# A change to a kernel

A Trainium2 kernel in Tile. Each change is traced through the code before it is run; then its result is given, and at the end why.

## The inputs

From the reference program:

~~~python
D_MODEL = 1024
BATCH = 1
SEQ = 512
DEPTH = 1
HEAD_DIM = 64
D_ATTN = D_MODEL // 2
D_RWKV = D_MODEL - D_ATTN
N_Q_HEADS = D_ATTN // HEAD_DIM
N_KV_HEADS = max(1, N_Q_HEADS // 4)
Q_PER_KV = N_Q_HEADS // N_KV_HEADS
D_KV = N_KV_HEADS * HEAD_DIM
WINDOW = 128
BLOCK = 128
N_BUCKETS = 32
MAX_DISTANCE = 128
N_RWKV_HEADS = D_RWKV // HEAD_DIM
LORA_DECAY = 64
LORA_ICLR = 64
LORA_GATE = 128
RWKV_COLS = 3 * D_RWKV + LORA_DECAY + LORA_ICLR + LORA_GATE
RWKV_SPLITS = (D_RWKV, 2 * D_RWKV, 3 * D_RWKV, 3 * D_RWKV + LORA_DECAY, 3 * D_RWKV + LORA_DECAY + LORA_ICLR)
D_IN = D_ATTN + 2 * D_KV + RWKV_COLS
D_FF = 4 * D_MODEL
CONV_WIDTH = 3
NORM_EPS = 1e-6
GN_EPS = 64e-5
NEG_INF = -1e30
DEPTH_2 = 2
ROT_DIM = HEAD_DIM // 4
ROPE_THETA = 500000.0
Q_BLOCK = 128
EPS = 1e-6
FOX_HEADS = D_MODEL // (2 * HEAD_DIM)
FOX_WIDTH = FOX_HEADS * HEAD_DIM
FOX_FGATE_BIAS = 3.0
DIFF_V_DIM = 2 * HEAD_DIM
DIFF_HEADS = D_MODEL // (2 * DIFF_V_DIM)
DSA_NOPE = HEAD_DIM - ROT_DIM
def setup_inputs(seed=0):
    out = dict(first_inputs(seed))
    for name, value in second_inputs(seed + 1).items():
        if name != "x":
            out[name + "_2"] = value
    return out
def setup_inputs(seed=0):
    import zlib
    import numpy as np
    out = dict(_drawn_inputs(seed))
    spreads = {}
    factors = {'norm_mix_post': 2.691,
     'norm_ffn_pre': 2.943,
     'norm_ffn_post': 3.988,
     'sinks': 4.297,
     'ln_x_g': 3.039,
     'attn_norm_2': 3.798,
     'ffn_norm_2': 4.288,
     'final_norm_2': 2.848,
     'ev_fgate_b_2': 5.496,
     'ev_lambda_q1_2': 3.653,
     'ev_lambda_k1_2': 2.684,
     'ev_subln_2': 7.25,
     'od_kv_norm_2': 8.0,
     'ffn_conv_b_2': 4.213}
    for name, (base, spread) in spreads.items():
        noise = np.random.default_rng([zlib.crc32(name.encode()), seed]).standard_normal(out[name].shape)
        drawn = base * np.exp(spread * noise) if base else spread * noise
        out[name] = __import__('jax').numpy.asarray(drawn.astype(out[name].dtype))
    for name, factor in factors.items():
        out[name] = (out[name] * factor).astype(out[name].dtype)
    return out
~~~

## The kernel

This version passes the check below. Parts that the changes do not touch are left out, as marked.

~~~python
import math
from contextlib import ExitStack, contextmanager
import numpy as np
import concourse.bass as bass
import concourse.tile as tile
from concourse import mybir
from concourse._compat import with_exitstack
F32 = mybir.dt.float32
F32R = mybir.dt.float32r
BF16 = mybir.dt.bfloat16
I32 = mybir.dt.int32
AF = mybir.ActivationFunctionType
OP = mybir.AluOpType
AX = mybir.AxisListType
PSUM = bass.MemoryType.PSUM
DRAM = bass.MemoryType.DRAM
P = 128
S = 512
D = 1024
NB = 4
HD = 64
NEG = -1e30
GONE = -3e38
KAPPA = math.exp(-0.5)
ROT = 16
INV_FREQ = np.array([1.0, 0.1939227432012558, 0.03760603070259094, 0.007292664609849453,
                     0.0014142135623842478, 0.00027424818836152554, 5.3182957344688475e-05,
                     1.0313385246263351e-05], np.float32)
TWO_PI_PARTS = (6.25, 0.033203125, -1.8e-05)
# ... lines 30 to 32 left out
F2 = {"z": 4, "za": 2, "zu": 2, "u": 3, "gh": 13, "gl": 13, "acc": 8}
M2 = {"ot": 7, "cT": 4, "aq": 2, "ak": 2, "avt": 2, "p": 4, "pT": 3, "PT": 4, "on": 2, "pre": 2}
M3 = {"ot": 4, "pre": 2, "rtmp": 1, "isc": 3, "irl": 2, "selb": 3, "kf": 4, "vd": 4, "PT": 3,
      "sq": 1, "sk": 1, "svt": 2, "e": 4, "sg": 2, "sc": 2, "cq": 4, "w3": 3}
GLOBAL = {"x": 8, "hh": 8, "hl": 8, "nsq": 2, "bc": 1}
PV = {}
def _pv_layout():
    at = 0
    for name, n in (("n_mix_pre", 8), ("n_mix_post", 8), ("n_ffn_pre", 8), ("n_ffn_post", 8), ("shift", 14),
                    ("w0", 4), ("a0", 4), ("k_k", 4), ("k_a", 4), ("r_k", 4), ("ln_g", 4), ("ln_b", 4),
                    ("attn_n0", 8), ("attn_n1", 8), ("ffn_n0", 8), ("ffn_n1", 8), ("final", 8),
                    ("subln", 1), ("kvn", 1), ("cw1", 256), ("cw2", 176), ("cw3", 176)):
        PV[name] = at
        at += n
    return at
NPV = _pv_layout()
class K:
    def __init__(self, tc, ctx, dbg):
        self.tc, self.nc, self.dbg = tc, tc.nc, dbg or {}
        self.c = ctx.enter_context(tc.tile_pool(name="cst", bufs=1))
        self.xp = ctx.enter_context(tc.tile_pool(name="xp", bufs=1))
        self.w = ctx.enter_context(tc.tile_pool(name="w", bufs=1))
        self.ps = ctx.enter_context(tc.tile_pool(name="ps", bufs=1, space=PSUM))
        self.dr = ctx.enter_context(tc.tile_pool(name="dr", bufs=1, space=DRAM))
        self.n = 0
    @contextmanager
    def phase(self, name, bufs, **banks):
        with self.tc.tile_pool(name=name, bufs=1) as self.t, self.tc.tile_pool(name="ps" + name, bufs=1, space=PSUM) as self.pp:
            self.bufs = bufs
            self.pbufs = banks or dict(qx=1, s=2, tr=2, o=1)
            self.nq = 0
            yield
    def slot(self, name, shape=(P, S), dt=F32, tag=None):
        self.n += 1
        tag = tag or name
        if tag in GLOBAL:
            return self.xp.tile(list(shape), dt, name=f"{name}_{self.n}", tag=tag, bufs=GLOBAL[tag])
        return self.t.tile(list(shape), dt, name=f"{name}_{self.n}", tag=tag, bufs=self.bufs.get(tag, 1))
    def small(self, name, n, dt=F32):
        self.n += 1
        return self.t.tile([P, n], dt, name=f"{name}_{self.n}", tag="s_" + name, bufs=self.bufs.get("s_" + name, 2))
    def pt(self, tag, bufs, shape=(P, S), dt=F32):
        self.n += 1
        return (self.ps if tag == "q" else self.pp).tile(list(shape), dt, name=f"{tag}_{self.n}", tag=tag, bufs=bufs)
    def psq(self):
        self.nq += 1
        if "qx" in self.pbufs and self.nq % 3 == 0:
            return self.pt("qx", self.pbufs["qx"])
        return self.pt("q", 2)
    def pss(self):
        return self.pt("s", self.pbufs["s"])
    def pstr(self, tag="tr"):
        return self.pt(tag, self.pbufs[tag])
    def pso(self):
        return self.pt("o", self.pbufs["o"])
    def const(self, name, ap, dt=F32):
        t = self.c.tile(list(ap.shape), ap.dtype, name=name)
        self.nc.sync.dma_start(t, ap)
        if dt != ap.dtype:
            u = self.c.tile(list(ap.shape), dt, name=name + "c")
            self.nc.vector.tensor_copy(u, t)
            return u
        return t
    def dump(self, name, ap):
        if name in self.dbg:
            self.nc.sync.dma_start(self.dbg[name], ap)
    def split(self, x, name):
        nc = self.nc
        hi, lo = self.slot(name + "h", dt=F32R), self.slot(name + "l", dt=F32R)
        nc.scalar.activation(hi, x, AF.Copy)
        nc.vector.tensor_tensor(lo, x, hi.bitcast(F32), op=OP.subtract)
        return hi, lo
    def rsqrt(self, v, n):
        nc = self.nc
        i, y, h, t = self.small("ri", n, I32), self.small("ry", n), self.small("rh", n), self.small("rt", n)
        nc.vector.tensor_scalar(i, v.bitcast(I32), 1, None, op0=OP.logical_shift_right)
        nc.vector.tensor_scalar(y.bitcast(I32), i, -1, 0x5F3759DF, op0=OP.mult, op1=OP.add)
        nc.vector.tensor_scalar(h, v, -0.5, None, op0=OP.mult)
        for _ in range(3):
            nc.vector.tensor_tensor(t, y, y, op=OP.mult)
            nc.vector.tensor_tensor(t, t, h, op=OP.mult)
            nc.vector.scalar_tensor_tensor(y, t, 1.5, y, op0=OP.add, op1=OP.mult)
        return y
    def bcast_rows(self, y, ptag="tr"):
        q = self.pstr(ptag)
        for b in range(y.shape[1]):
            self.nc.tensor.transpose(q[:, b * P:(b + 1) * P], y[:, b:b + 1].to_broadcast([P, P]), self.ident)
        return q
    def inv_rms(self, xs, eps, ptag="tr", cols=(0, S)):
# ... lines 122 to 124 left out
        nb = w // P
        ss = self.pstr(ptag)
        acc = None
        sqs = []
# ... lines 129 to 145 left out
    def scaled_tiles(self):
        return [(self.slot("hh", dt=F32R), self.slot("hl", dt=F32R)) for _ in range(8)]
    def scale(self, x, t, gm, cols=(0, S)):
        nc = self.nc
        c0, c1 = cols
        hi, lo = (u[:, c0:c1] for u in t)
        nc.scalar.activation(hi, x[:, c0:c1], AF.Identity, scale=gm)
        nc.vector.scalar_tensor_tensor(lo, x[:, c0:c1], gm, hi.bitcast(F32), op0=OP.mult, op1=OP.subtract)
    def scaled(self, xs, g):
        out = self.scaled_tiles()
        for m, x in enumerate(xs):
            self.scale(x, out[m], self.pv[:, g + m:g + m + 1])
        return out
    def rstd(self, xs, ptag="tr"):
        q = self.inv_rms(xs, 1e-6, ptag)
        bc = self.slot("bc")
        self.nc.scalar.activation(bc, q, AF.Copy)
        return bc
    def stream(self, ap):
        return Stream(self, ap)
    def dense(self, q, st, rhs, first=True, last=True, cols=(0, S), ws=None):
        nc = self.nc
        c0, c1 = cols
        n = len(rhs)
        for k, (xh, xl) in enumerate(rhs):
            wh, wl = ws[k] if ws else st.take()
            xh, xl, o = xh[:, c0:c1], xl[:, c0:c1], q[:, c0:c1]
            nc.tensor.matmul(o, wh, xh, start=(first and k == 0), stop=False)
            nc.tensor.matmul(o, wh, xl, start=False, stop=False)
            nc.tensor.matmul(o, wl, xh, start=False, stop=(last and k == n - 1))
    def proj(self, st, rhs):
        if st.ready:
            return st.ready.pop(0)
        q = self.psq()
        self.dense(q, st, rhs)
        return q
# ... lines 182 to 194 left out
    def to_rows(self, x, name, ptag="tr"):
        nc = self.nc
        q = self.pstr(ptag)
        for b in range(NB):
            nc.tensor.transpose(q[:, b * P:(b + 1) * P], x[:, b * P:(b + 1) * P], self.ident)
        o = self.slot(name)
        nc.scalar.activation(o, q, AF.Copy)
        return o
    def ffn(self, x, h, up, down, cw, nf, chunks, act, done, first=((0, S),), parts=((0, S),), after=None):
# ... lines 204 to 207 left out
        for ci, (f0, f1) in enumerate(chunks):
            g = []
            for f in range(f0, f1):
                z = []
                for part in range(2):
# ... lines 213 to 217 left out
                    nc.vector.tensor_tensor(v, q, bc, op=OP.mult)
                    nc.scalar.activation(y, v, AF.Identity, bias=col(3), scale=col(2))
                    nc.vector.scalar_tensor_tensor(y[:, 1:], v[:, :S - 1], col(1), y[:, 1:], op0=OP.mult, op1=OP.add)
                    nc.vector.scalar_tensor_tensor(y[:, 2:], v[:, :S - 2], col(0), y[:, 2:], op0=OP.mult, op1=OP.add)
# ... lines 222 to 250 left out
class Stream:
    def __init__(self, k, ap):
        self.k, self.ap, self.i, self.cur, self.ready, self.raw, self.units = k, ap, 0, None, [], None, []
    def fetch(self):
        k = self.k
        k.n += 1
        raw = k.w.tile([P, 8, P], F32, name=f"raw_{k.n}", tag="raw", bufs=3)
        k.nc.sync.dma_start(raw, self.ap[self.i // 8 + len(self.units)])
        self.raw = raw
    def take(self):
        k, nc = self.k, self.k.nc
        r = self.i % 8
        if r == 0:
            self.cur = self.units.pop(0) if self.units else self.unit()
        self.i += 1
        return self.cur[0][:, r], self.cur[1][:, r]
    def prepare(self, n):
        for _ in range(n):
            self.units.append(self.unit())
    def unit(self):
        k, nc = self.k, self.k.nc
        if self.raw is None:
            self.fetch()
        raw, self.raw = self.raw, None
        hi = k.w.tile([P, 8, P], F32R, name=f"wh_{k.n}", tag="wh", bufs=2)
        lo = k.w.tile([P, 8, P], F32R, name=f"wl_{k.n}", tag="wl", bufs=2)
        nc.scalar.activation(hi, raw, AF.Copy)
        nc.vector.tensor_tensor(lo, raw, hi.bitcast(F32), op=OP.subtract)
        return hi, lo
HALVES = ((0, S // 2), (S // 2, S))
def post_add(k, x, y, g, eps, cols, h, g2, ptag="tr"):
    nc = k.nc
    bc = k.inv_rms(y, eps, ptag, (0, cols[1] - cols[0]))
    def apply():
        for m in range(8):
            yc, xc = y[m], x[m][:, cols[0]:cols[1]]
            nc.vector.scalar_tensor_tensor(yc, yc, k.pv[:, g + m:g + m + 1], bc, op0=OP.mult, op1=OP.mult)
            (nc.vector if m == 0 else nc.gpsimd).tensor_tensor(xc, xc, yc, op=OP.add)
            k.scale(x[m], h[m], k.pv[:, g2 + m:g2 + m + 1], cols)
    return apply
M1 = {"u": 2, "rkv": 5, "bon": 2, "aab": 2, "vt": 2, "bht": 2, "kht": 2, "ar": 2, "RT": 1, "rq": 2, "rwo": 2,
      "sws": 2, "swp": 2, "swq": 4, "F": 2, "ST": 3, "s_hw0": 1, "s_om": 1, "s_ha0": 1, "s_hka": 1, "s_pc": 2}
def first_block(k, I):
# ... lines 294 to 300 left out
        def done(m, q, acc, cols):
            nc.vector.tensor_tensor(acc, acc, q, op=OP.add)
            if cols == HALVES[0]:
                y.append([acc])
            else:
                y[m].append(acc)
        def after(cols):
            i = HALVES.index(cols)
            if i == 0:
                h2.extend(k.scaled_tiles())
            else:
                st2.append(k.stream(I["ev_w_in"]))
            return post_add(k, x, [t[i] for t in y], PV["n_ffn_post"], 1e-6, cols, h2, PV["attn_n0"])
# ... lines 314 to 318 left out
def load_x(k, I):
    x = []
    for m in range(8):
        t = k.slot("x")
        k.nc.sync.dma_start(t, I["x"][:, m])
        x.append(t)
    return x
def first_mixer(k, I):
    nc = k.nc
    pv = k.pv
    C = 64
    def pcol(name, i):
        return pv[:, PV[name] + i:PV[name] + i + 1]
# ... lines 332 to 356 left out
    nc.sync.dma_start(tinit, I["c_tinit"])
    msk = k.slot("msk", (P, 2, C))
    nc.sync.dma_start(msk, I["c_rw"])
    oT, SW = {}, {}
    def swa_proj():
        SW["k"] = evac(k, k.proj(st, h), "swk", hbc)
        v = evac(k, k.proj(st, h), "u", hbc)
        SW["v"] = k.to_rows(v, "swv", "a")
        for j in range(4):
            SW["q", j] = evac(k, k.proj(st, h), "swq", hbc, 0.125)
    def swa_table():
        oh, rb = k.slot("sws"), k.small("rb", 8)
        nc.scalar.dma_start(oh[:32, :384], I["c_onehot"])
        nc.scalar.dma_start(rb[:32], I["rel_bias"])
        q = k.pstr("a")
        nc.tensor.matmul(q[:8, :384], rb[:32, :8], oh[:32, :384], start=True, stop=True)
        wm = k.slot("sws")
        nc.scalar.dma_start(wm[:8, :384], I["c_win"])
        vec = k.slot("swp")
        nc.vector.tensor_tensor(vec[:8, :384], q[:8, :384], wm[:8, :384], op=OP.add)
        scr = k.dr.tile([8, 384], F32, name="relscr")
        nc.scalar.dma_start(scr, vec[:8, :384])
        J = k.slot("J", (P, P))
        nc.scalar.dma_start(J, I["c_rev"])
        sk = k.small("sink", 8)
        nc.scalar.dma_start(sk, I["sinks"].partition_broadcast(P))
        SW.update(sink=sk, J=J, scr=scr)
    def shifted(i, name):
        q = k.proj(st, h)
        u = k.slot("u")
        nc.vector.tensor_tensor(u, q, hbc, op=OP.mult)
        y = k.slot(name)
        nc.scalar.activation(y, u, AF.Identity, scale=om[:, i:i + 1])
        nc.vector.scalar_tensor_tensor(y[:, 1:], u[:, :S - 1], pcol("shift", i), y[:, 1:], op0=OP.mult, op1=OP.add)
        return y
    swa_table()
    z = shifted(12, "z")
    nc.scalar.activation(z[0:64], z[0:64], AF.Tanh)
    sg = shifted(13, "sg")
    nc.scalar.activation(sg, sg, AF.Tanh, scale=0.5)
    nc.vector.tensor_scalar(sg, sg, 0.5, 0.5, op0=OP.mult, op1=OP.add)
    R = {}
    def chunks(t):
        return t.rearrange("p (c t) -> p c t", t=C)
    def stage_a(j):
        r, kt, v = shifted(j, "rkv"), shifted(4 + j, "rkv"), shifted(8 + j, "rkv")
        q = k.pss()
        nc.tensor.matmul(q, lora[0:64, j * P:(j + 1) * P], z[0:64], start=True, stop=True)
        ld = k.slot("ld")
        nc.scalar.activation(ld, q, AF.Tanh, bias=hw0[:, j:j + 1], scale=0.5)
        nc.vector.tensor_scalar(ld, ld, -0.5 * KAPPA, -0.5 * KAPPA, op0=OP.mult, op1=OP.add)
        cs = k.slot("cs")
        nc.vector.tensor_tensor_scan(cs, reset, ld, 0.0, op0=OP.mult, op1=OP.add)
        q = k.pss()
        nc.tensor.matmul(q, lora[64:128, j * P:(j + 1) * P], z[64:128], start=True, stop=True)
        th = k.slot("th")
        nc.scalar.activation(th, q, AF.Tanh, bias=ha0[:, j:j + 1], scale=0.5)
        dec, inv = k.slot("dec"), ld
        nc.scalar.activation(dec, cs, AF.Exp)
        nc.scalar.activation(inv, cs, AF.Exp, scale=-1.0)
        kk, sq = k.slot("kk"), k.slot("ksq")
        nc.vector.tensor_scalar(kk, kt, pcol("k_k", j), None, op0=OP.mult)
        nc.scalar.activation(sq, kk, AF.Square)
        n2 = k.pss()
        for b in range(NB):
            nc.tensor.matmul(n2[:, 2 * b:2 * b + 2], sq[:, b * P:(b + 1) * P], blk1[:, P:P + 2], start=True, stop=True)
        nv = k.small("nv", 8)
        nc.vector.tensor_scalar(nv, n2[:, :8], 1e-24, None, op0=OP.max)
        y = k.rsqrt(nv, 8)
        wide = k.slot("kti", (P, 8, 64))
        nc.vector.tensor_copy(wide, y[:, :, None].to_broadcast([P, 8, 64]))
        bc = k.pss()
        for b in range(NB):
            nc.tensor.transpose(bc[:, b * P:(b + 1) * P], wide[:, 2 * b:2 * b + 2].rearrange("p a b -> p (a b)"), k.ident)
        nc.vector.tensor_tensor(kk, kk, bc, op=OP.mult)
        kk3, dec3 = chunks(kk), chunks(dec)
        ar = k.slot("ar", (P, 8, 2, C))
        at3, rt = ar[:, :, 0], ar[:, :, 1]
        nc.vector.scalar_tensor_tensor(at3[:, :, 1:], kk3[:, :, 1:], -1.0, dec3[:, :, :C - 1], op0=OP.mult, op1=OP.mult)
        nc.vector.tensor_scalar(at3[:, :, 0:1], kk3[:, :, 0:1], -1.0, None, op0=OP.mult)
        nc.gpsimd.tensor_tensor(rt, chunks(r), dec3, op=OP.mult)
        t1 = k.slot("t1")
        nc.vector.tensor_scalar(t1, th, hka[:, j:j + 1], hka[:, 4 + j:5 + j], op0=OP.mult, op1=OP.add)
        nc.vector.scalar_tensor_tensor(kt, t1, 1.0, kt, op0=OP.add, op1=OP.mult)
        nc.vector.tensor_scalar(th, th, 0.5, 0.5, op0=OP.mult, op1=OP.add)
        bt, kti = sq, k.slot("kti")
        nc.gpsimd.tensor_tensor(bt, kk, th, op=OP.mult)
        nc.vector.tensor_tensor(bt, bt, inv, op=OP.mult)
        nc.vector.tensor_tensor(kti, kt, inv, op=OP.mult)
        rk = t1
        nc.vector.scalar_tensor_tensor(rk, r, pcol("r_k", j), kt, op0=OP.mult, op1=OP.mult)
        q = k.pss()
        nc.tensor.matmul(q, blk1[:, :P], rk, start=True, stop=True)
        bon = k.slot("bon")
        nc.vector.tensor_tensor(bon, v, q, op=OP.mult)
        last = dec3[:, :, C - 1:C].to_broadcast([P, 8, C])
        bh, kh = th, kk
        nc.gpsimd.tensor_tensor(chunks(bh), chunks(bt), last, op=OP.mult)
        nc.gpsimd.tensor_tensor(chunks(kh), chunks(kti), last, op=OP.mult)
        pc = k.small("pc", 8)
        nc.vector.tensor_copy(pc, dec3[:, :, C - 1])
        aab, aak = k.slot("aab", (P, 8, C)), k.slot("aak", (P, 8, C))
        aq = [k.slot("x", (P, 4, 2, C)) for _ in range(2)]
        for b in range(NB):
            for hh in range(2):
                hs = slice(64 * hh, 64 * hh + 64)
                q = k.pss()
                for c in range(2):
                    cs_ = slice(64 * c, 64 * c + 64)
                    ch = 2 * b + c
                    ts_ = slice(ch * C, ch * C + C)
                    both = ar[hs, ch].rearrange("p a t -> p (a t)")
                    nc.tensor.matmul(q[cs_, 0:128], bt[hs, ts_], both, start=True, stop=True)
                    nc.tensor.matmul(q[cs_, 128:256], kti[hs, ts_], both, start=True, stop=True)
                u = 2 * b + hh
                q3 = q[:, :256].rearrange("p (m t) -> p m t", t=C)
                nc.vector.tensor_tensor(aab[:, u], q3[:, 0], msk[:, 0], op=OP.mult)
                nc.vector.tensor_tensor(aak[:, u], q3[:, 2], msk[:, 0], op=OP.mult)
                nc.vector.tensor_tensor(aq[u // 4][:, u % 4], q3[:, 1:4:2], msk[:, 1:2].to_broadcast([P, 2, C]), op=OP.mult)
        vt, bht, kht = k.to_rows(v, "vt", "s"), k.to_rows(bh, "bht", "s"), k.to_rows(kh, "kht", "s")
        X = [k.slot("x", (P, 4, 2, 64)) for _ in range(2)]
        q = k.pss()
        at = cs
        nc.gpsimd.tensor_copy(chunks(at), at3)
        for b in range(NB):
            nc.tensor.transpose(q[:, b * P:(b + 1) * P], at[:, b * P:(b + 1) * P], k.ident)
        q2 = k.pss()
        for c in range(2):
            cs_ = slice(64 * c, 64 * c + 64)
            for u in range(8):
                nc.tensor.matmul(q2[cs_, u * 64:(u + 1) * 64], aak[cs_, u], vt[cs_, u * 64:(u + 1) * 64], start=True, stop=True)
        for i in range(2):
            nc.scalar.activation(X[i][:, :, 0], q[:, i * 256:(i + 1) * 256].rearrange("p (u d) -> p u d", d=64), AF.Copy)
            nc.scalar.activation(X[i][:, :, 1], q2[:, i * 256:(i + 1) * 256].rearrange("p (u d) -> p u d", d=64), AF.Copy)
        R[j] = dict(aab=aab, aq=aq, vt=vt, bht=bht, kht=kht, X=X, ar=ar, bon=bon, pc=pc)
    def inverse_rows(j):
        s2 = k.dr.tile([4, 32, 8, 32], F32, name=f"s2_{j}")
        M, T = k.slot("invm", (P, 32, 32)), k.slot("invt", (P, 8, 32))
        nc.gpsimd.tensor_copy(T, tinit)
        for g in range(4):
            i = g % 2
            nc.vector.transpose(out=M[32 * g:32 * g + 32], in_=R[j]["aab"][32 * g:32 * g + 32, :, 32 * i:32 * i + 32]
                                .rearrange("r u c -> r c u")[:, :, None, :].to_broadcast([32, 32, 4, 8]))
        tmp = k.slot("invp", (P, 256))
        for s in range(31):
            a, t = s // 4 + 1, 31 - s
            tv = tmp[:, :a * t].rearrange("p (a t) -> p a t", t=t)
            nc.vector.tensor_tensor(tv, T[:, :a, s:s + 1].to_broadcast([P, a, t]),
                                    M[:, s + 1:, s:s + 1].rearrange("p t o -> p o t").to_broadcast([P, a, t]), op=OP.mult)
            nc.vector.tensor_tensor(T[:, :a, s + 1:], T[:, :a, s + 1:], tv, op=OP.add)
        for g in range(4):
            nc.sync.dma_start(s2[g].rearrange("(i g) u c -> (g u) i c", g=4), T[32 * g:32 * g + 32])
        RT = k.slot("RT", (P, 8, P))
        nc.gpsimd.memset(RT, 0.0)
        for s4 in range(4):
            nc.sync.dma_start(RT[32 * s4:32 * s4 + 32, :, 32 * s4:32 * s4 + 32], s2[s4])
        R[j]["RT"] = RT
    def b_bank(j):
        return "s" if j == 3 else "b"
    def o_bank(j):
        return "o" if j == 3 else "bo"
    def inverse_join(j):
        RT, ab = R[j]["RT"], R[j]["aab"]
        Rc = k.slot("rq", (P, 8, 32))
        for c in range(2):
            o = 64 * c
            nc.vector.transpose(out=Rc[o:o + 32], in_=RT[o:o + 32, :, o:o + 32])
        q = k.pstr(b_bank(j))
        for c in range(2):
            o = 64 * c
            for u in range(8):
                nc.tensor.matmul(q[o + 32:o + 64, u * 32:(u + 1) * 32], ab[o:o + 32, u, 32:64], Rc[o:o + 32, u],
                                 start=True, stop=True, tile_position=(o, o + 32))
        Q = k.slot("rq", (P, 8, 32))
        for c in range(2):
            o = 64 * c + 32
            nc.scalar.activation(Q[o:o + 32], q[o:o + 32, :256].rearrange("p (u a) -> p u a", a=32), AF.Copy)
        q = k.pstr(b_bank(j))
        for c in range(2):
            o = 64 * c
            for u in range(8):
                nc.tensor.matmul(q[o:o + 32, u * 32:(u + 1) * 32], Q[o + 32:o + 64, u],
                                 RT[o + 32:o + 64, u, o + 32:o + 64], start=True, stop=True,
                                 tile_position=(o + 32, o))
        for c in range(2):
            o = 64 * c
            nc.scalar.activation(RT[o:o + 32, :, o + 32:o + 64],
                                 q[o:o + 32, :256].rearrange("p (u a) -> p u a", a=32), AF.Copy)
    RW = {}
    F = [k.slot("F", (P, 4, P)) for _ in range(2)]
    for f in F:
        nc.gpsimd.memset(f, 0.0)
    def stage_b(j):
        r = R[j]
        aq, vt, bht, kht, ar = r["aq"], r["vt"], r["bht"], r["kht"], r["ar"]
        WU = r["X"]
        for i in range(2):
            q = k.pstr(b_bank(j))
            for u in range(4):
                nc.tensor.matmul(q[:, u * P:(u + 1) * P], r["RT"][:, 4 * i + u], WU[i][:, u].rearrange("p a d -> p (a d)"),
                                 start=True, stop=True)
            nc.scalar.activation(WU[i], q.rearrange("p (u a d) -> p u a d", a=2, d=64), AF.Copy)
        for c in range(2):
            cs_ = slice(64 * c, 64 * c + 64)
            q = k.pstr(b_bank(j))
            for hh in range(2):
                hs = slice(64 * hh, 64 * hh + 64)
                for b in range(NB):
                    u = 2 * b + hh
                    nc.tensor.matmul(q[hs, b * 64:(b + 1) * 64], WU[u // 4][cs_, u % 4, 0], aq[u // 4][cs_, u % 4, 0],
                                     start=True, stop=True)
                    nc.tensor.matmul(q[hs, 256 + b * 64:320 + b * 64], WU[u // 4][cs_, u % 4, 0], bht[cs_, u * 64:(u + 1) * 64],
                                     start=True, stop=True)
            g4 = ar[:, c:8:2, 1]
            nc.vector.tensor_tensor(g4, g4, q[:, :256].rearrange("p (b t) -> p b t", t=64), op=OP.add)
            for hh in range(2):
                hs = slice(64 * hh, 64 * hh + 64)
                for i in range(2):
                    nc.scalar.activation(F[i][hs, c:4:2, hs], q[hs, 256 + i * 128:384 + i * 128].rearrange("p (b d) -> p b d", d=64),
                                         AF.Copy)
        qo = k.pstr(o_bank(j))
        S0 = None
        for ch in range(8):
            b, c = divmod(ch, 2)
            cs_ = slice(64 * c, 64 * c + 64)
            if ch < 7:
                q = k.pstr(b_bank(j))
                if ch:
                    nc.tensor.matmul(q[:, :P], F[ch // 4][:, ch % 4], S0, start=True, stop=True)
                for hh in range(2):
                    u = 2 * b + hh
                    hs = slice(64 * hh, 64 * hh + 64)
                    nc.tensor.matmul(q[hs, hs], kht[cs_, u * 64:(u + 1) * 64], vt[cs_, u * 64:(u + 1) * 64],
                                     start=(ch == 0), stop=False, skip_group_check=True)
                    nc.tensor.matmul(q[hs, hs], bht[cs_, u * 64:(u + 1) * 64], WU[u // 4][cs_, u % 4, 1],
                                     start=False, stop=True, skip_group_check=True)
                S1 = k.slot("ST", (P, P))
                if ch == 0:
                    nc.gpsimd.memset(S1, 0.0)
                    for hh in range(2):
                        hs = slice(64 * hh, 64 * hh + 64)
                        nc.vector.tensor_copy(S1[hs, hs], q[hs, hs])
                else:
                    nc.vector.scalar_tensor_tensor(S1, S0, r["pc"][:, ch:ch + 1], q[:, :P], op0=OP.mult, op1=OP.add)
            if ch:
                nc.tensor.matmul(qo[cs_, b * P:(b + 1) * P], ar[:, ch, 1], S0, start=True, stop=True)
            for hh in range(2):
                u = 2 * b + hh
                o = qo[cs_, u * 64:(u + 1) * 64]
                nc.tensor.matmul(o, aq[u // 4][cs_, u % 4, 0], WU[u // 4][cs_, u % 4, 1], start=(ch == 0), stop=False,
                                 skip_group_check=True)
                nc.tensor.matmul(o, aq[u // 4][cs_, u % 4, 1], vt[cs_, u * 64:(u + 1) * 64], start=False,
                                 stop=True, skip_group_check=True)
            S0 = S1
        q3 = qo.rearrange("p (u d) -> p u d", d=64)
        mu = k.small("mu", 8)
        nc.vector.tensor_reduce(mu, q3, axis=AX.X, op=OP.add)
        nc.vector.tensor_scalar(mu, mu, 1.0 / 64, None, op0=OP.mult)
        xc, sq = k.slot("xc", (P, 8, 64)), k.slot("xq", (P, 8, 64))
        nc.vector.tensor_tensor(xc, q3, mu[:, :, None].to_broadcast([P, 8, 64]), op=OP.subtract)
        nc.scalar.activation(sq, xc, AF.Square)
        va = k.small("va", 8)
        nc.vector.tensor_reduce(va, sq, axis=AX.X, op=OP.add)
        nc.vector.tensor_scalar(va, va, 1.0 / 64, 64e-5, op0=OP.mult, op1=OP.add)
        y = k.rsqrt(va, 8)
        nc.vector.tensor_tensor(xc, xc, y[:, :, None].to_broadcast([P, 8, 64]), op=OP.mult)
        q = k.pstr(b_bank(j))
        for b in range(NB):
            nc.tensor.transpose(q[:, b * P:(b + 1) * P], xc[:, 2 * b:2 * b + 2].rearrange("p a d -> p (a d)"), k.ident)
        t = k.slot("rwo")
        nc.scalar.activation(t, q, AF.Identity, bias=pcol("ln_b", j), scale=pcol("ln_g", j))
        nc.gpsimd.tensor_tensor(t, t, r["bon"], op=OP.add)
        q = k.pstr(b_bank(j))
        nc.tensor.matmul(q, gup[:, j * P:(j + 1) * P], sg, start=True, stop=True)
        nc.vector.tensor_tensor(t, t, q, op=OP.mult)
        k.dump(f"rw{j}", t)
        RW[j] = t
    def swa(j):
        kt, vt, qt = SW["k"], SW["v"], SW["q", j]
        rv = k.slot("sws", (P, 2, 256))
        for g in range(2):
            src = SW["scr"][j + 4 * g]
            nc.gpsimd.dma_start(rv[:, g], bass.AP(tensor=src.tensor, offset=src.offset, ap=[[1, P], [1, 256]]))
        q = k.pstr("a")
        nc.tensor.matmul(q, SW["J"], rv.rearrange("p g k -> p (g k)"), start=True, stop=True)
        bias = k.slot("swb", (P, 2, 256))
        nc.scalar.activation(bias, q.rearrange("p (g k) -> p g k", g=2), AF.Copy)
        sk = SW["sink"][:, j:j + 5:4]
        es, ls = k.small("es", 8), k.small("ls", 8)
        o = k.pso()
        def probs(b):
            k0 = max(b - 1, 0)
            nk = (b + 1 - k0) * P
            s = k.slot("sws", (P, 2, 256))
            for g in range(2):
                gs = slice(64 * g, 64 * g + 64)
                q = k.pstr("a")
                nc.tensor.matmul(q[:, :nk], qt[gs, b * P:(b + 1) * P], kt[gs, k0 * P:k0 * P + nk], start=True, stop=True)
                nc.vector.tensor_tensor(s[:, g, :nk], q[:, :nk], bias[:, g, 256 - nk:], op=OP.add)
            mx = k.small("mx", 2)
            nc.vector.tensor_reduce(mx, s[:, :, :nk], axis=AX.X, op=OP.max)
            nc.vector.tensor_tensor(mx, mx, sk, op=OP.max)
            nc.vector.tensor_scalar(mx, mx, -1.0, None, op0=OP.mult)
            nc.vector.tensor_tensor(es[:, 2 * b:2 * b + 2], mx, sk, op=OP.add)
            for g in range(2):
                i = 2 * b + g
                nc.scalar.activation(s[:, g, :nk], s[:, g, :nk], AF.Exp, bias=mx[:, g:g + 1], accum_out=ls[:, i:i + 1])
            return s
        def values(b, s):
            k0 = max(b - 1, 0)
            nn = b + 1 - k0
            nk = nn * P
            q = k.pstr("a")
            for g in range(2):
                for kb in range(nn):
                    nc.tensor.transpose(q[:, (g * nn + kb) * P:(g * nn + kb + 1) * P], s[:, g, kb * P:(kb + 1) * P], k.ident)
            pT = k.slot("swp")
            nc.scalar.activation(pT[:, :2 * nk], q[:, :2 * nk], AF.Copy)
            for g in range(2):
                for kb in range(nn):
                    nc.tensor.matmul(o[:, (2 * b + g) * 64:(2 * b + g + 1) * 64], pT[:, (g * nn + kb) * P:(g * nn + kb + 1) * P],
                                     vt[:, (k0 + kb) * P + 64 * g:(k0 + kb) * P + 64 * g + 64], start=(kb == 0), stop=(kb == nn - 1))
        prev = probs(0)
        for b in range(NB):
            cur = prev
            if b + 1 < NB:
                prev = probs(b + 1)
            values(b, cur)
        nc.scalar.activation(es, es, AF.Exp)
        nc.vector.tensor_tensor(ls, ls, es, op=OP.add)
        nc.vector.reciprocal(ls, ls)
        t = k.slot("swp", (P, 8, 64))
        nc.vector.tensor_tensor(t, o.rearrange("p (u d) -> p u d", d=64), ls[:, :, None].to_broadcast([P, 8, 64]), op=OP.mult)
        tf = t.rearrange("p u d -> p (u d)")
        q = k.pstr("a")
        for b in range(NB):
            nc.tensor.transpose(q[:, b * P:(b + 1) * P], tf[:, b * P:(b + 1) * P], k.ident)
        nc.scalar.activation(qt, q, AF.Copy)
    wo = k.stream(I["w_out"])
    y = []
    def out_first():
        rhs = [oT[j] for j in range(4)]
        for m in range(8):
            q = k.proj(wo, rhs)
            t = k.slot(("u", "u", "rkv", "rkv", "rkv", "rkv", "rkv", "kti")[m])
            nc.scalar.activation(t, q, AF.Copy)
            y.append(t)
    stage_a(0)
    inverse_rows(0)
    swa_proj()
    stage_a(1)
    inverse_rows(1)
    inverse_join(0)
    stage_b(0)
    swa(0)
    swa(1)
    stage_a(2)
    inverse_rows(2)
    inverse_join(1)
    stage_b(1)
    swa(2)
    swa(3)
    stage_a(3)
    inverse_rows(3)
    inverse_join(2)
    stage_b(2)
    inverse_join(3)
    stage_b(3)
    oT[0] = k.split(SW["q", 0], "h")
    oT[1] = k.split(SW["q", 1], "h")
    oT[2] = k.split(SW["q", 2], "h")
    oT[3] = k.split(SW["q", 3], "h")
    oT[4 + 0] = k.split(RW[0], "h")
    oT[4 + 1] = k.split(RW[1], "h")
    out_first()
    oT[4 + 2] = k.split(RW[2], "h")
    oT[4 + 3] = k.split(RW[3], "h")
    x = load_x(k, I)
    i0 = wo.i
    apply, hn = [], k.scaled_tiles()
    for cols in HALVES:
        wo.i = i0
        c0, c1 = cols
        for m in range(8):
            q = k.psq()
            k.dense(q, wo, [oT[4 + j] for j in range(4)], cols=cols)
            nc.vector.tensor_tensor(y[m][:, c0:c1], y[m][:, c0:c1], q[:, c0:c1], op=OP.add)
        if cols[1] == S:
            up = k.stream(I["w_ffn_up"])
        apply.append(post_add(k, x, [t[:, c0:c1] for t in y], PV["n_mix_post"], 1e-6, cols, hn, PV["n_ffn_pre"], "s"))
    for f in apply:
        f()
    return x, hn, up
def finish_rows(k, o, scale=None, tag="h", on="on", ptag="tr"):
# ... lines 751 to 753 left out
    if scale is not None:
        nc.vector.tensor_tensor(t, o3, scale[:, :, None].to_broadcast([P, 8, 64]), op=OP.mult)
    else:
        nc.scalar.activation(t, o3, AF.Copy)
    tf = t.rearrange("p u d -> p (u d)")
    q = k.pstr(ptag)
    for b in range(NB):
        nc.tensor.transpose(q[:, b * P:(b + 1) * P], tf[:, b * P:(b + 1) * P], k.ident)
    return k.split(q, tag)
def rope_tables(k, I):
# ... lines 764 to 774 left out
    k.cos, k.sin = k.c.tile([P, S], F32, name="cosT"), k.c.tile([P, S], F32, name="sinT")
    nc.scalar.activation(k.sin, ang, AF.Sin, scale=inv[:, 1:2])
    nc.scalar.activation(t, ang, AF.Abs)
    half = k.c.tile([P, 1], F32, name="halfpi")
    nc.gpsimd.memset(half, math.pi / 2)
    nc.scalar.activation(k.cos, t, AF.Sin, scale=-1.0, bias=half)
    k.rot = k.const("rot", I["c_rot"])
def _two_pi():
    parts, rest = [], 2 * math.pi
    for _ in range(3):
        m, e = math.frexp(rest)
        c = math.ldexp(math.floor(m * 256), e - 8)
        parts.append(c)
        rest -= c
    parts.append(rest)
    return parts
def rope(k, q, name, bc, scale=None):
    nc = k.nc
    x = evac(k, q, "pre", bc, scale)
    q = k.pstr()
    nc.tensor.matmul(q, k.rot, x, start=True, stop=True)
    t, u = k.slot("rtmp"), k.slot(name)
    nc.vector.tensor_tensor(t, q, k.sin, op=OP.mult)
    nc.gpsimd.tensor_tensor(u, x, k.cos, op=OP.mult)
    nc.vector.tensor_tensor(u, u, t, op=OP.add)
    return u
def evac(k, q, name, bc, scale=None):
    t = k.slot(name)
    if scale is None:
        k.nc.vector.tensor_tensor(t, q, bc, op=OP.mult)
    else:
        k.nc.vector.scalar_tensor_tensor(t, q, scale, bc, op0=OP.mult, op1=OP.mult)
    return t
def plain(k, q, name):
    t = k.slot(name)
    k.nc.scalar.activation(t, q, AF.Copy)
    return t
def rows_T(k, p, b, i, tag="pT"):
    nc = k.nc
    q = k.pstr()
    for kb in range(b + 1):
        nc.tensor.transpose(q[:, kb * P:(kb + 1) * P], p[:, kb * P:(kb + 1) * P], k.ident)
    t = k.slot(tag)
    n = (b + 1) * P
    if i % 2:
        nc.vector.tensor_copy(t[:, :n], q[:, :n])
    else:
        nc.scalar.activation(t[:, :n], q[:, :n], AF.Copy)
    return t
def put_T(k, p, b, i, pt):
    nc = k.nc
    q = k.pstr()
    for kb in range(b + 1):
        nc.tensor.transpose(q[:, kb * P:(kb + 1) * P], p[:, kb * P:(kb + 1) * P], k.ident)
    dst, src = pt[:, b:4 * b + 1:3], q[:, :(b + 1) * P].rearrange("p (c t) -> p c t", t=P)
    if i % 2:
        nc.vector.tensor_copy(dst, src)
    else:
        nc.scalar.activation(dst, src, AF.Copy)
def values(k, pts, v):
    o = k.pso()
    for kb in range(NB):
        for hh in range(2):
            k.nc.tensor.matmul(o[64 * hh:64 * hh + 64, kb * P:], v(kb, hh), pts[hh][:, 4 * kb:3 * kb + NB].rearrange("p c t -> p (c t)"), start=(kb == 0),
                               stop=(kb == NB - 1), skip_group_check=True)
    return o
def divided(k, o, ls, name):
# ... lines 842 to 844 left out
    wide = k.slot("wide", (P, 8, 64))
    nc.gpsimd.tensor_copy(wide, rl[:, :, None].to_broadcast([P, 8, 64]))
    q = k.pstr()
    for b in range(NB):
        nc.tensor.transpose(q[:, b * P:(b + 1) * P], wide[:, 2 * b:2 * b + 2].rearrange("p a d -> p (a d)"), k.ident)
# ... lines 850 to 854 left out
def project_out(k, w, x, oT, parts, name):
    wo = k.stream(w)
    for part in parts:
        for m in range(8):
            q = k.proj(wo, [oT[j] for j in part])
            k.nc.vector.tensor_tensor(x[m], x[m], q, op=OP.add)
    for m in range(8):
        k.dump(f"{name}_{m}", x[m])
def even_layer(k, I, x, h, st):
# ... lines 864 to 881 left out
    nc.vector.tensor_tensor(ft[:16], q[:16], bc[:16], op=OP.mult)
    q = k.pstr()
    for b in range(NB):
        nc.tensor.transpose(q[:, b * 16:(b + 1) * 16], ft[:16, b * P:(b + 1) * P], k.ident[:16, :16])
# ... lines 886 to 892 left out
    nc.vector.tensor_tensor(z3, zr3[:, :, 0:8], zr3[:, :, 8:16], op=OP.add)
    nc.vector.tensor_tensor(z3, z3, fb[:, None, :].to_broadcast([P, NB, 8]), op=OP.add)
    az, e, den, s1, s2, lf = (k.small(n, 32) for n in ("az", "e", "den", "s1", "s2", "lf"))
    nc.vector.scalar_tensor_tensor(az, z, -1.0, z, op0=OP.mult, op1=OP.min)
# ... lines 897 to 909 left out
    for b in range(1, NB):
        nc.vector.tensor_tensor(pb[:, 8 * b:8 * b + 8], pb[:, 8 * b - 8:8 * b], lf[:, 8 * b - 8:8 * b], op=OP.add)
    q = k.pstr()
    nc.tensor.matmul(q[:, :32], k.tri, lf, start=True, stop=False)
    nc.tensor.matmul(q[:, :32], k.ones, pb, start=False, stop=True)
    cc, ch, cl = k.small("cc", 32), k.small("ch", 32, F32R), k.small("cl", 32)
    nc.scalar.activation(cc, q[:, :32], AF.Copy)
    nc.scalar.activation(ch, cc, AF.Copy)
    nc.vector.tensor_tensor(cl, cc, ch.bitcast(F32), op=OP.subtract)
    c4 = [a.rearrange("p (b g i) -> p g b i", g=2, i=4) for a in (ch.bitcast(F32), cl)]
    CL, CR = [], []
    for g in range(2):
# ... lines 922 to 929 left out
        for src, dst in ((L, CL), (Rr, CR)):
            q = k.pstr()
            for b in range(NB):
                nc.tensor.transpose(q[:, b * P:(b + 1) * P], src[:, b].rearrange("p i r -> p (i r)"), k.ident)
# ... lines 934 to 936 left out
    def fox_proj(j):
        qt = evac(k, k.proj(st, h), "aq", bc, 0.125)
        kt = evac(k, k.proj(st, h), "ak", bc)
        vt = k.to_rows(evac(k, k.proj(st, h), "av", bc), "avt")
        return qt, kt, vt
    def fox(j, qt, kt, vt):
        ls8 = k.small("ls8", 8)
        pts = [k.slot("PT", (P, 13, P)) for _ in range(2)]
        for b in range(NB):
            for hh in range(2):
                hd = 2 * j + hh
                hs = slice(64 * hh, 64 * hh + 64)
                g, i = divmod(hd, 4)
                n = (b + 1) * P
                ex = [(CL[g][32 * i:32 * i + 32, b * P:(b + 1) * P], CR[g][32 * i:32 * i + 32, :n], 0),
                      (k.identb, k.causb, b * P)]
                q = k.pss()
                nc.tensor.matmul(q[:, :n], qt[hs, b * P:(b + 1) * P], kt[hs, :n], start=True, stop=False)
                nc.tensor.matmul(q[:, :n], ex[0][0], ex[0][1], start=False, stop=False, tile_position=(32 * i, 0))
                nc.tensor.matmul(q[:, b * P:n], k.identb, k.causb, start=False, stop=True)
# ... lines 957 to 959 left out
                p = k.slot("p")
                nc.scalar.activation(p[:, :n], q[:, :n], AF.Exp, bias=nm, accum_out=ls8[:, u:u + 1])
                put_T(k, p, b, u, pts[hh])
        o = values(k, pts, lambda kb, hh: vt[:, kb * P + 64 * hh:kb * P + 64 * hh + 64])
# ... lines 964 to 975 left out
    def diff_proj(j):
        qt = rope(k, k.proj(st, h), "aq", bc, 0.125)
        kt = rope(k, k.proj(st, h), "ak", bc)
        vt = k.to_rows(evac(k, k.proj(st, h), "av", bc), "avt")
        return qt, kt, vt
    def diff(j, qt, kt, vt):
        ls1 = k.small("ls1", 4)
        o = k.pso()
        for b in range(NB):
            n = (b + 1) * P
            ps, l12 = [], k.small("l12", 2)
            for hh in range(2):
                hs = slice(64 * hh, 64 * hh + 64)
                q = k.pss()
                nc.tensor.matmul(q[:, :n], qt[hs, b * P:(b + 1) * P], kt[hs, :n], start=True, stop=False)
                nc.tensor.matmul(q[:, b * P:n], k.identb, k.causb, start=False, stop=True)
                nm = k.small("nm", 1)
                nc.vector.tensor_reduce(nm, q[:, :n], axis=AX.X, op=OP.max, negate=True)
                p = k.slot("p")
                nc.scalar.activation(p[:, :n], q[:, :n], AF.Exp, bias=nm,
                                     accum_out=(ls1[:, b:b + 1] if hh == 0 else l12[:, 1:2]))
                ps.append(p)
# ... lines 998 to 1007 left out
        t = k.slot("on", (P, NB, P))
        nc.vector.tensor_tensor(t, o.rearrange("p (b d) -> p b d", d=P), rl[:, :, None].to_broadcast([P, NB, P]), op=OP.mult)
        sq, va = k.slot("osq", (P, NB, P)), k.small("va", 4)
        for b in range(NB):
            nc.scalar.activation(sq[:, b], t[:, b], AF.Square, accum_out=va[:, b:b + 1])
        nc.vector.tensor_scalar(va, va, 1.0 / P, 1e-6, op0=OP.mult, op1=OP.add)
        y = k.rsqrt(va, 4)
        nc.vector.tensor_tensor(t, t, y[:, :, None].to_broadcast([P, NB, P]), op=OP.mult)
        q = k.pstr()
        for b in range(NB):
            nc.tensor.transpose(q[:, b * P:(b + 1) * P], t[:, b], k.ident)
# ... lines 1019 to 1037 left out
def pv1(k, name, i=0):
    return k.pv[:, PV[name] + i:PV[name] + i + 1]
def odd_layer(k, I, x):
# ... lines 1041 to 1049 left out
    nc.scalar.activation(ikd[64:128], t0[0:64], AF.Copy)
    q = k.pstr()
    for b in range(NB):
        nc.tensor.transpose(q[:, b * P:(b + 1) * P], t0[:, b * P:(b + 1) * P], k.ident)
# ... lines 1054 to 1057 left out
    for b in range(1, NB):
        n = (b + 1) * P
        sc = k.slot("isc")
        for i in range(4):
            hs = slice(64 * (i % 2), 64 * (i % 2) + 64)
            q = k.pss()
            nc.tensor.matmul(q[:, :n], iq[i // 2][hs, b * P:(b + 1) * P], ikd[hs, :n], start=True, stop=True)
            rl = k.slot("irl")
            nc.scalar.activation(rl[:, :n], q[:, :n], AF.Relu)
# ... lines 1067 to 1080 left out
    for j in range(4):
        q = k.pstr()
        nc.tensor.matmul(q, wuk[:, j], ckv, start=True, stop=False)
        nc.tensor.matmul(q, skr, t0, start=False, stop=True)
        kfull.append(plain(k, q, "kf"))
    vd = []
    for b in range(NB):
        q = k.pstr()
        nc.tensor.matmul(q, ckv[:, b * P:(b + 1) * P], wuv, start=True, stop=True)
        vd.append(plain(k, q, "vd"))
    def topk(b):
        n = (b + 1) * P
        sc = sel[b]
        m8s = []
        for r in range(16):
            m8 = k.small("m8", 8)
            nc.vector.max(out=m8, in_=sc[:, :n])
            nc.vector.match_replace(out=sc[:, :n], in_to_replace=m8, in_values=sc[:, :n], imm_value=GONE)
        sb = k.slot("selb", (P, S), BF16)
        nc.vector.tensor_scalar(sb[:, :n], sc[:, :n], GONE, NEG, op0=OP.not_equal, op1=OP.mult)
        sel[b] = sb
    def sb_proj(j):
        qt = evac(k, k.proj(st, h), "sq", bc, 0.125)
        kt = evac(k, k.proj(st, h), "sk", bc)
        vt = k.to_rows(evac(k, k.proj(st, h), "sv", bc), "svt")
        return qt, kt, vt
    def stick(j, qt, kt, vt):
        pts = [k.slot("PT", (P, 13, P)) for _ in range(2)]
        for b in range(NB):
            n = (b + 1) * P
            for hh in range(2):
                hs = slice(64 * hh, 64 * hh + 64)
                q = k.pss()
                nc.tensor.matmul(q[:, :n], qt[hs, b * P:(b + 1) * P], kt[hs, :n], start=True, stop=False)
                nc.tensor.matmul(q[:, b * P:n], k.identb, k.strictb, start=False, stop=True)
                a, r = k.slot("e"), k.slot("sg")
# ... lines 1117 to 1125 left out
    def dsa_proj(j):
        return rope(k, k.proj(st, h), "cq", bc, 0.125)
    def dsa(j, qt):
        kt = kfull[j]
        ls8 = k.small("ls8", 8)
        pts = [k.slot("PT", (P, 13, P)) for _ in range(2)]
        for b in range(NB):
            for hh in range(2):
                hs = slice(64 * hh, 64 * hh + 64)
                n = (b + 1) * P
                q = k.pss()
                nc.tensor.matmul(q[:, :n], qt[hs, b * P:(b + 1) * P], kt[hs, :n], start=True, stop=False)
                nc.tensor.matmul(q[:, :n], k.identb, k.causb if b == 0 else sel[b][:, :n], start=False, stop=True)
                u = 2 * b + hh
                nm = k.small("nm", 1)
                nc.vector.tensor_reduce(nm, q[:, :n], axis=AX.X, op=OP.max, negate=True)
                p = k.slot("e")
                nc.scalar.activation(p[:, :n], q[:, :n], AF.Exp, bias=nm, accum_out=ls8[:, u:u + 1])
                put_T(k, p, b, u, pts[hh])
        o = values(k, pts, lambda kb, hh: vd[kb][:, (2 * j + hh) * 64:(2 * j + hh + 1) * 64])
# ... lines 1146 to 1158 left out
def ffn2(k, I, x, layer, out=None):
    nc = k.nc
    def done(m, q, acc, cols):
        xc = x[m][:, cols[0]:cols[1]]
        nc.gpsimd.tensor_tensor(xc, xc, acc, op=OP.add)
        nc.vector.tensor_tensor(xc, xc, q, op=OP.add)
        if cols[1] == S:
            k.dump(f"x{4 + 2 * layer}_{m}", x[m])
    def after(cols):
        c0, c1 = cols
        bc = k.inv_rms(x, 1e-6, "tr", cols)
        def apply():
            for m in range(8):
                t = x[m][:, c0:c1]
                nc.vector.scalar_tensor_tensor(t, t, pv1(k, "final", m), bc, op0=OP.mult, op1=OP.mult)
                nc.sync.dma_start(out[:, m, c0:c1], t)
        return apply
# ... lines 1176 to 1178 left out
def net(ctx, tc, I, out, dbg=None, stages=(1, 2, 3)):
# ... lines 1180 to 1183 left out
    k.ones = k.c.tile([P, P], F32, name="ones")
    nc.gpsimd.memset(k.ones, 1.0)
    k.identb = k.c.tile([P, P], BF16, name="identb")
# ... lines 1187 to 1191 left out
    k.c = ctx.enter_context(tc.tile_pool(name="cst2", bufs=1))
    k.caus = k.const("caus", I["c_caus"])
    k.causb = k.c.tile([P, P], BF16, name="causb")
    nc.vector.tensor_copy(k.causb, k.caus)
    k.tri = k.const("tri", I["c_tri"])
    k.strictb = k.c.tile([P, P], BF16, name="strictb")
# ... lines 1198 to 1214 left out
def _units(w, cols, rows=None):
    w = np.asarray(w)
    kt = w.shape[0] // P
    parts = []
    for c in cols:
        blk = w[:, c] if len(c) == P else np.concatenate([w[:, c], np.zeros((w.shape[0], P - len(c)), w.dtype)], 1)
        parts.append(blk.reshape(kt, P, P))
    return _pack(np.concatenate(parts))
def _pack(tiles):
    n = len(tiles)
    return np.ascontiguousarray(tiles.reshape(n // 8, 8, P, P).transpose(0, 2, 1, 3))
def _down(w, chunks):
    w = np.asarray(w)
    t = w.reshape(w.shape[0] // P, P, 8, P).transpose(2, 0, 1, 3)
    return _pack(np.concatenate([t[:, a:b].reshape(-1, P, P) for a, b in chunks]))
def layout(inp):
# ... lines 1231 to 1242 left out
    perm = np.concatenate([head(j) for j in range(4)] + [512 + r(512)])
    out["w_out"] = np.concatenate([_units(wo[perm[h]], [128 * m + r(128) for m in range(8)]) for h in (slice(0, 512), slice(512, 1024))])
    nf = 32
    out["w_ffn_up"] = _units(a["w_ffn_up"][0], [o + 128 * f + r(128) for f in range(nf) for o in (0, 128 * nf)])
# ... lines 1247 to 1251 left out
    out["ev_w_f"] = w[:, 1536:1544].reshape(8, P, 8).transpose(1, 0, 2)
    halves = lambda w, hs: np.concatenate([_units(w[h], [t(0, m) for m in range(8)]) for h in hs])
    out["ev_w_out"] = halves(a["ev_w_out_2"][0], (slice(0, 512), slice(512, 1024)))
    w = a["od_w_in_2"][0]
    out["od_w_in"] = _units(w, [np.concatenate([916 + r(64), 640 + r(16), 912 + r(4)]), t(656, 0), t(656, 1), t(512, 0)]
                            + [t(o, j) for j in range(4) for o in (980, 1492, 2004)] + [t(0, j) for j in range(4)])
    out["od_w_out"] = halves(a["od_w_out_2"][0], (slice(512, 1024), slice(0, 512)))
    nf = 22
    for l in range(2):
# ... lines 1261 to 1326 left out
def kernel(**inputs):
# ... lines 1328 to 1331 left out
    I = {n: nc.dram_tensor(f"in_{n}", v.shape, mybir.dt.from_np(v.dtype), kind="ExternalInput").ap()
         for n, v in arrays.items()}
    out = nc.dram_tensor("out", (P, 8, S), F32, kind="ExternalOutput").ap()
# ... lines 1335 to 1340 left out
~~~

## The check

Each version is built for the chip and then run in the instruction-level simulator with its race detector on. The run must end, and the outputs must be finite and agree with the reference within bounds. A version can fail by a data race, a semaphore race, a deadlock, NaN or inf, wrong values, a read of memory that it has not written, or a refusal by the build. The simulator fills memory that was never written with NaN and refuses most reads of bytes that still belong to an earlier tile. Tile gives a tile its slot at its first write; tiles of one tag take their slots in the order in which the code first writes them, while other ready work may be reordered; a deadlock over slots is found when the kernel is built. The race detector takes semaphore waits and drains, with what follows from them, as order. Queue order serves between TensorE's matmuls and transposes, except in the row-tile case below; on another engine it does not order a compute instruction's write after an earlier compute instruction's read, whatever the distance. It also counts as data races, when nothing orders them, two engines on one PSUM bank and 32-partition quadrant, reads included; two matmuls from different row tiles of one tiling mode into one bank and quadrant; and two Pool instructions in which different Q7 cores both read or both write the same 16 partitions, the cores being counted from each operand's start partition. A wait on an engine's compute instruction covers its earlier compute instructions. Most reads of SBUF or PSUM bytes last written under another tensor's name are refused, padding included.

## Change 1, to the kernel above

~~~diff
--- before.py
+++ after.py
@@ -457,22 +457,24 @@
         nc.vector.tensor_copy(pc, dec3[:, :, C - 1])
         aab, aak = k.slot("aab", (P, 8, C)), k.slot("aak", (P, 8, C))
         aq = [k.slot("x", (P, 4, 2, C)) for _ in range(2)]
-        for b in range(NB):
+        before, upto = msk[:, 0:1].to_broadcast([P, 2, C]), msk[:, None, 1:2].to_broadcast([P, 2, 2, C])
+        for i in range(2):
             for hh in range(2):
                 hs = slice(64 * hh, 64 * hh + 64)
                 q = k.pss()
-                for c in range(2):
-                    cs_ = slice(64 * c, 64 * c + 64)
-                    ch = 2 * b + c
-                    ts_ = slice(ch * C, ch * C + C)
-                    both = ar[hs, ch].rearrange("p a t -> p (a t)")
-                    nc.tensor.matmul(q[cs_, 0:128], bt[hs, ts_], both, start=True, stop=True)
-                    nc.tensor.matmul(q[cs_, 128:256], kti[hs, ts_], both, start=True, stop=True)
-                u = 2 * b + hh
-                q3 = q[:, :256].rearrange("p (m t) -> p m t", t=C)
-                nc.vector.tensor_tensor(aab[:, u], q3[:, 0], msk[:, 0], op=OP.mult)
-                nc.vector.tensor_tensor(aak[:, u], q3[:, 2], msk[:, 0], op=OP.mult)
-                nc.vector.tensor_tensor(aq[u // 4][:, u % 4], q3[:, 1:4:2], msk[:, 1:2].to_broadcast([P, 2, C]), op=OP.mult)
+                for b2 in range(2):
+                    for c in range(2):
+                        cs_ = slice(64 * c, 64 * c + 64)
+                        ch = 4 * i + 2 * b2 + c
+                        ts_ = slice(ch * C, ch * C + C)
+                        both = ar[hs, ch].rearrange("p a t -> p (a t)")
+                        nc.tensor.matmul(q[cs_, 256 * b2:256 * b2 + 128], bt[hs, ts_], both, start=True, stop=True)
+                        nc.tensor.matmul(q[cs_, 256 * b2 + 128:256 * b2 + 256], kti[hs, ts_], both, start=True, stop=True)
+                q4 = q.rearrange("p (u m t) -> p u m t", m=4, t=C)
+                us = slice(4 * i + hh, 4 * i + 4, 2)
+                nc.vector.tensor_tensor(aab[:, us], q4[:, :, 0], before, op=OP.mult)
+                nc.vector.tensor_tensor(aak[:, us], q4[:, :, 2], before, op=OP.mult)
+                nc.vector.tensor_tensor(aq[i][:, hh:4:2], q4[:, :, 1:4:2], upto, op=OP.mult)
         vt, bht, kht = k.to_rows(v, "vt", "s"), k.to_rows(bh, "bht", "s"), k.to_rows(kh, "kht", "s")
         X = [k.slot("x", (P, 4, 2, 64)) for _ in range(2)]
         q = k.pss()
~~~

### Trace

1. The diff has one hunk, in `stage_a`.
- New names `before` and `upto` are broadcast views of `msk` (shape (128, 2, 64)).
- The outer loop `b in range(NB)` becomes `i in range(2)`, and an inner `b2 in range(2)` is added. Each `k.pss()` tile (tag "s", 128 x 512 fp32, one bank) now takes eight matmuls over 512 columns instead of four over 256.
- `ch` becomes `4 * i + 2 * b2 + c`.
- `q3` becomes `q4` with dims (p, u=2, m=4, t=64). The three VectorE writes go to `aab[:, us]`, `aak[:, us]` and `aq[i][:, hh:4:2]`.
- The count of "s" tiles in this block falls from 8 to 4, and the VectorE instructions from 24 to 12. No SBUF tile is added.

2. Does `ch` still visit the same chunks? The old value was `2 * b + c`; with b = 2i + b2 this is 4i + 2·b2 + c.
- i=0, b2=0: ch 0, 1, with `ts_` 0:64 and 64:128.
- i=0, b2=1: ch 2, 3.
- i=1, b2=0: ch 4, 5.
- i=1, b2=1: ch 6, 7, last `ts_` 448:512.
`ar` has shape (P, 8, 2, C), so ch = 7 is its last index, and `bt` and `kti` have 512 columns. All eight chunks are visited for each `hh`.

3. Do the matmul outputs fit the tile and the bank? For b2=0 the columns are 0:128 and 128:256; for b2=1 they are 256:384 and 384:512. Each output is 64 partitions (`cs_`) by 128 columns, matching a 64-column stationary operand and `both` of 2 x 64 = 128 columns. The highest byte is 512 x 4 = 2048, the end of the 2 KiB bank. With c = 0, 1 covering partitions 0:64 and 64:128, all 128 x 512 elements of `q` are written before `q4` is read, so no stale PSUM bytes are read.

4. Do the extra `start=True` matmuls in one bank damage earlier results? The Trainium skill, "PSUM — Partial Sum Buffer", states that a first matmul clears the written-bits of the whole bank on the quadrants it writes, but not the data. Each of the eight matmuls has `start=True, stop=True`, so each overwrites its own columns and none accumulates onto a result whose bits were cleared. The b2=0 data stays in place when the b2=1 matmuls clear the bits.

5. Does one bank now receive writes from two row tiles? The row tile follows the start partition of `bt[hs, ...]`, `kti[hs, ...]` and `ar[hs, ch]`. `hs` is fixed by `hh`, and `q = k.pss()` sits inside the `hh` loop and outside the `b2` loop, so all eight writes into one `q` come from one row tile: rows 0:64 for hh=0, rows 64:128 for hh=1. The merged dimension is b, not hh. The two values of c are column tiles on disjoint quadrants. Across tiles, the hh=0 and hh=1 trips use separate `pss()` tiles; where a slot is reused, the new tile's first write waits for the release of the old one, which depends on its VectorE readers, which themselves waited on the old matmuls. That semaphore chain orders the row tiles.

6. Does the column layout of `q4` match the old `q3`? `"p (u m t) -> p u m t"` with m=4, t=64 gives u = 512 / 256 = 2, and column = 256·u + 64·m + t. So u is b2, m=0 and m=1 are `bt` against the two halves of `both`, and m=2 and m=3 are `kti` against them. This is the old `q3` layout repeated at offset 256.

7. Does `us` select the right units? The old unit was 2b + hh = 4i + 2·b2 + hh. `slice(4 * i + hh, 4 * i + 4, 2)` gives:
- i=0, hh=0: slice(0, 4, 2) = 0, 2.
- i=0, hh=1: slice(1, 4, 2) = 1, 3.
- i=1, hh=0: slice(4, 8, 2) = 4, 6.
- i=1, hh=1: slice(5, 8, 2) = 5, 7.
Each has two entries in b2 order, and together they cover 0 to 7 once. `aab` and `aak` are fully written before `aak[cs_, u]` and `inverse_rows` read them.

8. `aq`: the old target was `aq[u // 4][:, u % 4]`. With u = 4i + 2·b2 + hh and 2·b2 + hh at most 3, u // 4 = i and u % 4 = 2·b2 + hh. `hh:4:2` gives 0, 2 for hh=0 and 1, 3 for hh=1, again in b2 order. Both `aq` tiles are filled completely, and `aq[0]` is first written on trip i=0, ahead of `aq[1]` on trip i=1, then `X[0]` and `X[1]`; the order of first writes on tag "x" is unchanged.

9. Masks. `msk[:, 0:1]` is (P, 1, 64), broadcast to (P, 2, 64) with step 0 over u, so both units get mask 0, as `msk[:, 0]` gave each unit before. `msk[:, None, 1:2]` is (P, 1, 1, 64), broadcast to (P, 2, 2, 64), mask 1 on all four blocks. `msk` is written by `nc.sync.dma_start(msk, I["c_rw"])` before `stage_a(0)`, and that DMA covers both masks.

10. Are the operands legal? `aab[:, us]` is (128, 2, 64) with steps 128 and 1; `q4[:, :, 0]` is (128, 2, 64) with steps 256 and 1. The third instruction has output (128, 2, 2, 64) with steps 256, 64, 1, a PSUM input `q4[:, :, 1:4:2]` with steps 256, 128, 1, and a mask with steps 0, 0, 1. That is three free dims per operand. The Trainium skill, "DVE: scalar operands, raw-bit mode, write accounting and state across instructions", names the two-tensor layout as three 3-D patterns, and "SBUF — State Buffer" states that partitions come from dim 0 alone and later dims are steps along the row, so three free dims fill those patterns exactly. The furthest element of the PSUM input is 64 + 256 + 128 + 63 = 511, and of the output for hh=1 it is 128 + 256 + 64 + 63 = 511, both inside their rows. Each instruction has one PSUM input and one SBUF input, all fp32, all starting at partition 0.

11. Bank conflicts and slots. All three readers of `q` are on VectorE and follow all eight matmuls in the code, so TensorE and VectorE are serialized on the bank by the dependencies on `q`. The bank count for tag "s" is set in lines of `first_block` that are left out. Each `q` is written, read and released before the code asks for the next, so a single slot suffices; the removed tiles take away only their own slot waits. The strided writes for hh=0 and hh=1 interleave in `aab` but name disjoint elements.

12. Every index, mask and column maps onto the old computation, every byte read is written first, and each `q` tile keeps a single row tile. The riskiest new access is the three-free-dim `tensor_tensor` into `aq[i][:, hh:4:2]` with the double-broadcast `upto`, which fits the instruction layout by step 10. The next is the full bank of eight matmuls, closed by `q = k.pss()` standing inside the `hh` loop. The version is expected to pass.

Verdict before the run: it passes the check (chance of passing: 93 in 100).

### Result

The version passed the check.

## Why change 1 passed

A near version failed with a data race:

~~~text
PsumBankConflict: PSUM bank conflict (core 0): PE WRITE(s_106_486) and the earlier PE WRITE(s_106_486) both use PSUM bank 3, partitions 0-31, and nothing orders them: the earlier instruction is PE instruction #186 and engine PE is only synchronized with PE instructions through #173. PSUM collision: two Tensor Engine matmuls from different row tiles (stationary operands at SBUF partitions 0 and 64, tiling mode 64x64) write the same PSUM bank quadrant (partitions 0-63 and 0-63) without ordering. The PE array runs different row tiles of one tiling mode concurrently; on trn2 this is NRT error 1004 (PSUM_COLLISION) at 4 or more fp32 columns per matmul and silently wrong sums at 1-2 columns.
[cut]
~~~

From that version to this one (the hunks that bear on the fault; one other is left out):

~~~diff
--- before.py
+++ after.py
@@ -458,20 +458,22 @@
         aab, aak = k.slot("aab", (P, 8, C)), k.slot("aak", (P, 8, C))
         aq = [k.slot("x", (P, 4, 2, C)) for _ in range(2)]
-        for b in range(NB):
-            q = k.pss()
+        before, upto = msk[:, 0:1].to_broadcast([P, 2, C]), msk[:, None, 1:2].to_broadcast([P, 2, 2, C])
+        for i in range(2):
             for hh in range(2):
                 hs = slice(64 * hh, 64 * hh + 64)
-                for c in range(2):
-                    cs_ = slice(64 * c, 64 * c + 64)
-                    ch = 2 * b + c
-                    ts_ = slice(ch * C, ch * C + C)
-                    both = ar[hs, ch].rearrange("p a t -> p (a t)")
-                    nc.tensor.matmul(q[cs_, 256 * hh:256 * hh + 128], bt[hs, ts_], both, start=True, stop=True)
-                    nc.tensor.matmul(q[cs_, 256 * hh + 128:256 * hh + 256], kti[hs, ts_], both, start=True, stop=True)
-            q4 = q.rearrange("p (u m t) -> p u m t", m=4, t=C)
-            before, upto = msk[:, 0:1].to_broadcast([P, 2, C]), msk[:, None, 1:2].to_broadcast([P, 2, 2, C])
-            nc.vector.tensor_tensor(aab[:, 2 * b:2 * b + 2], q4[:, :, 0], before, op=OP.mult)
-            nc.vector.tensor_tensor(aak[:, 2 * b:2 * b + 2], q4[:, :, 2], before, op=OP.mult)
-            nc.vector.tensor_tensor(aq[b // 2][:, 2 * (b % 2):2 * (b % 2) + 2], q4[:, :, 1:4:2], upto, op=OP.mult)
+                q = k.pss()
+                for b2 in range(2):
+                    for c in range(2):
+                        cs_ = slice(64 * c, 64 * c + 64)
+                        ch = 4 * i + 2 * b2 + c
+                        ts_ = slice(ch * C, ch * C + C)
+                        both = ar[hs, ch].rearrange("p a t -> p (a t)")
+                        nc.tensor.matmul(q[cs_, 256 * b2:256 * b2 + 128], bt[hs, ts_], both, start=True, stop=True)
+                        nc.tensor.matmul(q[cs_, 256 * b2 + 128:256 * b2 + 256], kti[hs, ts_], both, start=True, stop=True)
+                q4 = q.rearrange("p (u m t) -> p u m t", m=4, t=C)
+                us = slice(4 * i + hh, 4 * i + 4, 2)
+                nc.vector.tensor_tensor(aab[:, us], q4[:, :, 0], before, op=OP.mult)
+                nc.vector.tensor_tensor(aak[:, us], q4[:, :, 2], before, op=OP.mult)
+                nc.vector.tensor_tensor(aq[i][:, hh:4:2], q4[:, :, 1:4:2], upto, op=OP.mult)
         vt, bht, kht = k.to_rows(v, "vt", "s"), k.to_rows(bh, "bht", "s"), k.to_rows(kh, "kht", "s")
         X = [k.slot("x", (P, 4, 2, 64)) for _ in range(2)]
~~~

The change could most easily have broken in the choice of the dimension that is merged into the 512-column bank. The deciding rule stands in the message and in the Trainium skill, "PSUM — Partial Sum Buffer": two matmuls from different row tiles of one tiling mode may not write one bank and quadrant unordered.

The row tile follows the start partition of `bt[hs, ts_]` and `kti[hs, ts_]`, so `hh` sets it. The near version had `q = k.pss()` above `for hh in range(2)`. There hh=0 wrote columns 0:256 and hh=1 columns 256:512 of one tile, on the same `cs_` partitions, with no reader between them. That fits the message: the same tile `s_106_486` on both sides, stationary operands at partitions 0 and 64, tiling mode 64x64, outputs on partitions 0-63. The message does not name the pair; likely it is a c=0 write of hh=0 and a c=0 write of hh=1. Disjoint columns do not separate them.

This version merges `b2` instead and keeps `q = k.pss()` inside the `hh` loop, so all eight matmuls into one tile share one `hs`. The original loop was protected by the same placement. A reused slot is handed over only after the VectorE readers of the old tile. A run on the chip: not run.

The trace in hindsight. Step 5 decided it: it traced the row tile to `hs` and found `q = k.pss()` inside the `hh` loop, which is the placement that the near version lacked. Step 11 touched the left-out bank count for tag "s" and closed without it. Step 10 inferred from the instruction layout that three free dims with the double-broadcast `upto` are legal; the result settles that for the build and the simulator, not for the chip. Step 12 ranked that operand above the shared bank; the near version's failure lay at the bank.

To carry over. When several matmul groups of one tiling mode that write the same quadrants are merged into one PSUM tile to fill a bank, check that the merged loop index does not change the start partition of the stationary operand; unless a wait or an explicit drain orders the groups, groups with different start partitions have to write different banks, here by keeping the tile allocation inside the loop that sets that partition.
